# A change to a kernel

A Trainium2 kernel in Tile for eight cores. Each change is traced through the code before it is run; then its result is given, and at the end why.

## The inputs

From the reference program:

~~~python
D_MODEL = 2048
BATCH = 1
SEQ = 512
DEPTH = 1
HEAD_DIM = 128
N_HEADS = D_MODEL // HEAD_DIM
N_HEADS_A = N_HEADS // 2
N_HEADS_B = N_HEADS - N_HEADS_A
WIDTH_A = N_HEADS_A * HEAD_DIM
WIDTH_B = N_HEADS_B * HEAD_DIM
DIL_CONFIGS = ((128, 1), (512, 4), (2048, 16))
DIL_BLOCK = 128
NSA_KV_GROUPS = 2
NSA_HPG = N_HEADS_B // NSA_KV_GROUPS
KV_WIDTH_B = NSA_KV_GROUPS * HEAD_DIM
CMP_BLOCK = 32
CMP_STRIDE = 16
CMP_HIDDEN = 2 * HEAD_DIM
SEL_BLOCK = 64
SEL_TOP_N = 16
SEL_FORCED_LOCAL = 2
SEL_Q_CHUNK = 64
FORCE_BONUS = 1.0e3
WIN_SIZE = 512
WIN_BLOCK = 128
N_GATES = 3
FFN_HIDDEN = -(-(8 * D_MODEL) // (3 * 256)) * 256
RMS_EPS = 1e-6
NEG_INF = -1e30
COL_SIZES = (WIDTH_A, WIDTH_A, WIDTH_A,
             WIDTH_B,
             KV_WIDTH_B, KV_WIDTH_B,
             KV_WIDTH_B, KV_WIDTH_B,
             KV_WIDTH_B, KV_WIDTH_B,
             N_HEADS_B * N_GATES)
P_IN = sum(COL_SIZES)
kernel_name = "hybrid_dilated_nsa_swiglu_block"
def setup_float32(seed: int = 0) -> dict:
    key = jax.random.key(0)
    ks = jax.random.split(key, 20)
    f32 = jnp.float32
    nrm = lambda k, shape, fan_in: jax.random.normal(k, shape, f32) * (fan_in ** -0.5)
    gain = lambda k, shape: 1.0 + 0.02 * jax.random.normal(k, shape, f32)
    return {
        "x": jax.random.normal(ks[0], (BATCH, SEQ, D_MODEL), f32),
        "norm1_g": gain(ks[1], (DEPTH, D_MODEL)),
        "w_in": nrm(ks[2], (DEPTH, D_MODEL, P_IN), D_MODEL),
        "cmp_pe_k": 0.1 * jax.random.normal(ks[3], (DEPTH, CMP_BLOCK, HEAD_DIM), f32),
        "cmp_w1_k": nrm(ks[4], (DEPTH, CMP_BLOCK * HEAD_DIM, CMP_HIDDEN), CMP_BLOCK * HEAD_DIM),
        "cmp_w2_k": nrm(ks[5], (DEPTH, CMP_HIDDEN, HEAD_DIM), CMP_HIDDEN),
        "cmp_pe_v": 0.1 * jax.random.normal(ks[6], (DEPTH, CMP_BLOCK, HEAD_DIM), f32),
        "cmp_w1_v": nrm(ks[7], (DEPTH, CMP_BLOCK * HEAD_DIM, CMP_HIDDEN), CMP_BLOCK * HEAD_DIM),
        "cmp_w2_v": nrm(ks[8], (DEPTH, CMP_HIDDEN, HEAD_DIM), CMP_HIDDEN),
        "grp_norm_a": gain(ks[9], (DEPTH, WIDTH_A)),
        "grp_norm_b": gain(ks[10], (DEPTH, WIDTH_B)),
        "w_out": nrm(ks[11], (DEPTH, WIDTH_A + WIDTH_B, D_MODEL), WIDTH_A + WIDTH_B),
        "norm2_g": gain(ks[12], (DEPTH, D_MODEL)),
        "w_gate": nrm(ks[13], (DEPTH, D_MODEL, FFN_HIDDEN), D_MODEL),
        "w_up": nrm(ks[14], (DEPTH, D_MODEL, FFN_HIDDEN), D_MODEL),
        "w_down": nrm(ks[15], (DEPTH, FFN_HIDDEN, D_MODEL), FFN_HIDDEN),
        "final_g": gain(ks[16], (D_MODEL,)),
    }
def setup_float32(seed=0):
    import zlib
    import numpy as np
    out = dict(_drawn_inputs(seed))
    spreads = {}
    factors = {'norm1_g': 2.71,
     'cmp_pe_k': 8.0,
     'grp_norm_a': 15.389,
     'grp_norm_b': 15.802,
     'norm2_g': 5.2,
     'final_g': 8.433,
     'cmp_pe_v': 3.109}
    for name, (base, spread) in spreads.items():
        noise = np.random.default_rng([zlib.crc32(name.encode()), seed]).standard_normal(out[name].shape)
        drawn = base * np.exp(spread * noise) if base else spread * noise
        out[name] = __import__('jax').numpy.asarray(drawn.astype(out[name].dtype))
    for name, factor in factors.items():
        out[name] = (out[name] * factor).astype(out[name].dtype)
    return out
def setup_inputs():
    return {k: jnp.asarray(v).astype(jnp.bfloat16) for k, v in setup_float32(0).items()}
~~~

## The kernel

This version passes the check below. Lines that stand in the diff are not repeated here, as marked.

~~~python
import numpy as np
import concourse.bass as bass
from concourse import mybir
from concourse.libnrt import (
    PhysicalAddress,
    get_dma_mask_from_physical,
    logical_to_physical_core_id,
)
BF = mybir.dt.bfloat16
F32 = mybir.dt.float32
ACTF = mybir.ActivationFunctionType
ALU = mybir.AluOpType
AX = mybir.AxisListType
S, D, HD = 512, 2048, 128
FF = 5632
FC = FF // 8
NODE = 128
NEG = -1e30
EPS = 1e-6
SCALE = 1.0 / float(np.sqrt(128.0))
C8 = ("core_a", "core_b", "hbm")
def input_shard_spec():
    return {
        "w_gate": (None, None, C8),
        "w_up": (None, None, C8),
        "w_down": (None, C8, None),
        "w_out": (None, None, C8),
        "norm2_g": (None, C8),
        "grp_norm_a": (None, C8),
        "grp_norm_b": (None, C8),
    }
def _tables():
    i = np.arange(1, 17, dtype=np.float64)
    slopes = np.exp2(-8.0 * i / 16).astype(np.float32).astype(np.float64)
    sa, sb = slopes[0::2], slopes[1::2]
    p = np.arange(128)[:, None]
    j = np.arange(512)[None, :]
    d = p + 384 - j
    mult = ((d >= 0) & (d <= 128)).astype(int) + ((d >= 0) & (d % 4 == 0)) + ((d >= 0) & (d % 16 == 0))
    lnm = np.where(mult > 0, np.log(np.maximum(mult, 1)), 0.0)
    t = np.arange(512).reshape(4, 128).T[:, :, None]
    c = np.arange(31)[None, None, :]
    rel = t - (16 * c + 31)
    out = np.zeros((8, 128, 1024 + 124), np.float32)
    for r in range(8):
        out[r, :, 0:512] = np.where(mult > 0, -sa[r] * d + lnm, NEG)
        out[r, :, 512:1024] = np.where(d >= 0, -sb[r] * d, NEG)
        out[r, :, 1024:] = np.where(rel >= 0, -sb[r] * rel, NEG).reshape(128, 124)
    return out
def _group_plan(node_parity):
    phys_of = [logical_to_physical_core_id(lg, node_parity, trn_type="TRN2") for lg in range(NODE)]
    progs = {}
    for lg, ps in enumerate(phys_of):
        first = lg - lg % 4
        taken, writes = 0, []
        for pd in phys_of[first : first + 4]:
            free = get_dma_mask_from_physical(ps, pd) & ~taken
            mine = [e for e in range(16) if free >> e & 1][:4]
            assert len(mine) == 4
            eng = sum(1 << e for e in mine)
            taken |= eng
            writes.append((pd, eng))
        progs[ps] = (lg % 8, writes)
    return progs
def _group_send(tc, cc, sem, pieces_of_rank):
    plans = {}
    for arm in tc.SwitchCoreId([mybir.EngineType.Pool], n=4 * NODE):
        par = arm.node_id_4 & 1
        if par not in plans:
            plans[par] = _group_plan(par)
        rank, writes = plans[par][arm.pa.phys]
        trs = []
        for pd, eng in writes:
            pa = PhysicalAddress.from_phys(pd)
            pieces = [
                ([src], [bass.Dst(dst, rid=pa.rid, pnc=pa.pnc, write_sem=sem.sem)])
                for src, dst in pieces_of_rank(rank)
            ]
            trs.append(bass.RemoteDMATransfer(dma_engine_mask=eng, pieces=pieces))
        cc.remote_dma_fused(trs)
def kernel(tc, ins, outs):
    nc = tc.nc
    out = outs[0]
    pid = nc.partition_id()
    r4 = pid % 4
    G8 = [list(range(8))]
    v, s, g, te = nc.vector, nc.scalar, nc.gpsimd, nc.tensor
# ... lines 88 to 99 stand in the diff
        T = lambda name, shape, dt=BF: cst.tile(shape, dt, name=name)
        O = lambda name, shape, off, dt=BF: ovl.tile(shape, dt, name=name, offset=off)
        xt = [O(f"xt{i}", [128, D], 40960 + 4096 * i) for i in range(4)]
        ident = T("ident", [128, 128], F32)
        identb = T("identb", [128, 128])
        ones32 = T("ones32", [128, 128], F32)
        vecs = T("vecs", [128, 128])
# ... lines 107 to 168 stand in the diff
        v.memset(mhalf[:], -0.5)
        onesb = T("onesb", [128, 4])
        v.memset(onesb[:], 0.0)
        v.memset(onesb[:, 0:1], 1.0)
        v.memset(onesb[:, 3:4], 1.0)
        sel16 = T("sel16", [16, 2])
        v.tensor_copy(sel16[:, :], ident[0:16, 0:16].rearrange("p (r a) -> p a r", a=2)[:, :, 0])
        for r in range(1, 8):
            v.tensor_tensor(sel16[:], sel16[:], ident[0:16, 2 * r : 2 * r + 2], op=ALU.add)
        vps = ptp.tile([128, 1024], BF, tag="tp")
# ... lines 179 to 195 stand in the diff
            def bcast(dst, src, **kw):
                sem = take()
                dst = dst[:, :] if dst in fall else dst[:]
                n = cc.remote_dma_broadcast_einops(dst, src, remote_sem=sem, **kw)
                cc.wait_inc(sem, n, acquire=[dst])
            def rsqrt_cols(dst, src, mul, n):
                tmp = wk.tile([128, 8], F32, tag="rsq")
                v.tensor_scalar(tmp[:, 0:n], src, mul, EPS, op0=ALU.mult, op1=ALU.add)
                g.tensor_tensor(dst, tmp[:, 0:n], mhalf[:, 0:n], op=ALU.pow)
            def bcast_cols(dst, cols, n):
                ps = ptp.tile([128, 512], F32, tag="tp")
                for i in range(n):
                    dg = wk.tile([128, 128], F32, tag="dg32")
                    v.tensor_scalar(dg[:], ident[:], cols[:, i : i + 1], None, op0=ALU.mult)
                    te.matmul(ps[:, 128 * i : 128 * i + 128], ones32[:], dg[:], start=True, stop=True)
                v.tensor_copy(dst, ps[:, 0 : 128 * n])
            xT = O("xT", [128, 16, S], 24576)
            ssq = T("ssq", [128, 4], F32)
            rstd = T("rstd", [128, 4], F32)
            rbc = T("rbc", [128, S], F32)
            junk = O("junk", [128, D], 65536)
            junk2 = T("junk2", [128, 256])
            kvT = T("kvT", [128, S])
            kaT, qaT, qbT = T("kaT", [128, S]), T("qaT", [128, S]), T("qbT", [128, S])
# ... lines 220 to 226 stand in the diff
                        ps = ptp.tile([128, 8, 128], BF, tag="tp")
                        for j in range(8):
                            k = 8 * q + j
                            te.transpose(ps[:, j, :], xt[i][:, 128 * k : 128 * k + 128], identb[:])
                        v.tensor_tensor(
                            xT[:, 8 * q : 8 * q + 8, 128 * i : 128 * i + 128],
                            ps[:],
                            vc[:, 8 * q : 8 * q + 8].unsqueeze(2).to_broadcast([128, 8, 128]),
# ... lines 235 to 251 stand in the diff
                        te.matmul(ps[:, 0:195], xT[:, k, 128 * i : 128 * i + 128], wt[:, k, 0:195], start=k == 0, stop=k == 15)
                    rc = rstd[:, i : i + 1]
                    s.activation(vsw[:, i, :], ps[:, 128:192], ACTF.Copy, scale=rc)
                    s.activation(vA[:, i, :], ps[:, 0:128], ACTF.Copy, scale=rc)
                    gx = wk.tile([128, 3], F32, tag="gx")
                    v.tensor_scalar(gx[:], ps[:, 192:195], rc, 0.5, op0=ALU.mult, op1=ALU.mult)
# ... lines 258 to 325 stand in the diff
                dg = wk.tile([128, 128], BF, tag="dgb")
                if gate is None:
                    v.tensor_scalar(dg[:], identb[:], ri[:], None, op0=ALU.mult)
# ... lines 329 to 337 stand in the diff
                pt = ptp.tile([128, 512], F32, tag="tp")
# ... lines 339 to 383 stand in the diff
            def out_half(h):
                for ii in range(2):
                    i = 2 * h + ii
                    cs = slice(128 * ii, 128 * ii + 128)
                    pss = pac.tile([128, 512], F32, tag="acc")
                    te.matmul(pss[:, 0:2], ssall[h][:, cs], sel16[:], start=True, stop=True)
                    ro = wk.tile([128, 2], F32, tag="ro")
                    rsqrt_cols(ro[:], pss[:, 0:2], 1.0 / 1024, 2)
                    pab = []
                    for a in range(2):
                        ps = pmm.tile([128, 512], F32, tag="mm")
                        for r in range(8):
                            te.matmul(ps[:, 0:256], oall[h][:, r, a, cs], wo[:, 8 * a + r, :], start=r == 0, stop=r == 7)
                        pab.append(ps)
                    hh = hres[:, i, :]
                    v.scalar_tensor_tensor(hh, pab[0][:, 0:256], ro[:, 0:1], xown[:, i, :], op0=ALU.mult, op1=ALU.add)
                    v.scalar_tensor_tensor(hh, pab[1][:, 0:256], ro[:, 1:2], hh, op0=ALU.mult, op1=ALU.add)
                    s.activation(junk2[:], hh, ACTF.Square, accum_out=s2send[h][:, ii : ii + 1])
                    hb = wk.tile([128, 256], BF, tag="hb")
                    v.tensor_copy(hb[:], hh)
                    pt = ptp.tile([128, 1024], BF, tag="tp")
                    for j in range(2):
                        te.transpose(pt[:, 128 * j : 128 * j + 128], hb[:, 128 * j : 128 * j + 128], identb[:])
                        v.tensor_scalar(hsend[h][:, j, cs], pt[:, 128 * j : 128 * j + 128], vc[:, 16 + j : 17 + j], None, op0=ALU.mult)
                bcast(hall[h], hsend[h][:], repeat="R p a f -> S p R a f")
                bcast(s2all[h], s2send[h][:], repeat="R p a -> S p R a")
            actT = O("actT", [128, 6, S], 57344)
            def ffn_half(h):
                hs = slice(256 * h, 256 * h + 256)
                s2 = wk.tile([128, 2], F32, tag="s2")
                v.tensor_reduce(s2[:], s2all[h][:].rearrange("p r a -> p a r"), axis=AX.X, op=ALU.add)
                r2 = wk.tile([128, 2], F32, tag="r2")
                rsqrt_cols(r2[:], s2[:], 1.0 / D, 2)
                rb = O(f"rb{h}", [128, 256], 69632 + 1024 * h, F32)
                bcast_cols(rb[:], r2, 2)
                def proj(c0):
                    ps = pmm.tile([128, 512], F32, tag="mm")
# ... lines 421 to 444 stand in the diff
                    ps = pmm.tile([128, 512], F32, tag="mm")
                    for k in range(6):
                        kk = 128 if k < 5 else 64
                        te.matmul(
                            ps[:], actT[0:kk, k, 128 * i : 128 * i + 128], wdn[0:kk, k, 512 * c : 512 * c + 512],
                            start=k == 0, stop=k == 5,
                        )
                    if c % 2:
                        s.copy(pb[:, 512 * c : 512 * c + 512], ps[:])
                    else:
                        v.tensor_copy(pb[:, 512 * c : 512 * c + 512], ps[:])
# ... lines 456 to 462 stand in the diff
                s.activation(junk2[:], ps[:, 0:256], ACTF.Square, accum_out=sq[:])
                p1 = pac.tile([128, 512], F32, tag="acc")
# ... lines 465 to 482 stand in the diff
~~~

## The check

Each version is built for the chip and then run in the instruction-level simulator with its race detector on. The run must end, and the outputs must be finite and agree with the reference within bounds. A version can fail by a data race, a semaphore race, a deadlock, NaN or inf, wrong values, a read of memory that it has not written, or a refusal by the build. The simulator fills memory that was never written with NaN and refuses most reads of bytes that still belong to an earlier tile. Tile gives a tile its slot at its first write; tiles of one tag take their slots in the order in which the code first writes them, while other ready work may be reordered; a deadlock over slots is found when the kernel is built.

## Change 1, to the kernel above

~~~diff
--- before.py
+++ after.py
@@ -88,12 +88,14 @@
     tabs_d = nc.inline_tensor(_tables(), "biastabs")
     ident_d = nc.inline_tensor(np.eye(128, dtype=np.float32), "ident32")
     bo = np.kron(np.eye(16), np.ones((8, 8))).astype(np.float32)
+    sel8_d = nc.inline_tensor(np.tile(np.eye(8, dtype=np.float32), (1, 16)), "sel8")
     blk_d = nc.inline_tensor(bo, "blockones")
     with (
         tc.sbuf_pool(name="cst", bufs=1) as cst,
         tc.sbuf_pool(name="ovl", bufs=1) as ovl,
         tc.sbuf_pool(name="wk", bufs=3) as wk,
-        tc.psum_pool(name="pmm", bufs=4) as pmm,
+        tc.psum_pool(name="pmm", bufs=2) as pmm,
+        tc.psum_pool(name="psc", bufs=2) as psc,
         tc.psum_pool(name="ptp", bufs=2) as ptp,
         tc.psum_pool(name="pac", bufs=2) as pac,
     ):
@@ -107,62 +109,78 @@
         wd = O("wd", [128, 16, 512], 0)
         wt = O("wt", [128, 16, 196], 16384)
         tabs = T("tabs", [128, 1148], F32)
-        w1k, w1v = O("w1k", [128, 32, 64], 57344), O("w1v", [128, 32, 64], 61440)
+        w1k, w1v = O("w1k", [128, 8, 256], 57344), O("w1v", [128, 8, 256], 61440)
         w2k, w2v = T("w2k", [128, 2, 128]), T("w2v", [128, 2, 128])
         wo = T("wo", [128, 16, 256])
         wgu = [O("wgu0", [128, 4, 2 * FC], 40960)] + [T(f"wgu{i}", [128, 4, 2 * FC]) for i in range(1, 4)]
         wdn = O("wdn", [128, 6, D], 0)
         xown = T("xown", [128, 4, 256])
-        gf = T("gf", [128, 256])
+        gf = O("gf", [128, 256], 64768)
+        gf8 = O("gf8", [8, 256], 63488)
+        sel8 = O("sel8", [8, 128], 64000, F32)
+        sel8b = O("sel8b", [8, 128], 64512)
         blk = T("blk", [128, 128], F32)
         x2 = ins["x"][0]
         w_in = ins["w_in"][0].rearrange("(k p) c -> p k c", p=128)
         sy = nc.sync
+        flow = []
+        def ld(dst, src, depth=3):
+            inst = sy.dma_start(out=dst, in_=src)
+            if len(flow) >= depth:
+                tc.add_manual_dep(
+                    inst.ins,
+                    flow[-depth].ins.name,
+                    mybir.DependencyInfo(mybir.DependencyClass.Sync, mybir.DependencyReason.DATA),
+                    reason="bounded prefetch queue",
+                )
+            flow.append(inst)
         def wcol(dst, off, n):
-            sy.dma_start(out=dst, in_=w_in[:, :, bass.ds(off, n)])
-        sy.dma_start(out=xt[0][:], in_=x2[0:128, :])
+            ld(dst, w_in[:, :, bass.ds(off, n)])
+        ld(xt[0][:], x2[0:128, :])
         s.dma_start(out=ident[:], in_=ident_d[:, :])
-        sy.dma_start(out=xt[1][:], in_=x2[128:256, :])
         g.memset(vecs[:], 0.0)
         s.dma_start(out=vecs[0:16, :], in_=ins["norm1_g"][0].rearrange("(k p) -> k p", p=128))
-        s.dma_start(out=vecs[16:18, :], in_=ins["norm2_g"][0].rearrange("(k p) -> k p", p=128))
-        s.dma_start(out=vecs[18:19, :], in_=ins["grp_norm_a"][0:1, :])
-        s.dma_start(out=vecs[19:20, :], in_=ins["grp_norm_b"][0:1, :])
-        s.dma_start(out=vecs[32:64, :], in_=ins["cmp_pe_k"][0])
-        s.dma_start(out=vecs[64:96, :], in_=ins["cmp_pe_v"][0])
-        for t, off in enumerate((4096, 4352, 4608, 5120)):
-            wcol(wd[:, :, 32 * t : 32 * t + 32], pid * 32 + off, 32)
-        sy.dma_start(out=xt[2][:], in_=x2[256:384, :])
-        sy.dma_start(out=xt[3][:], in_=x2[384:512, :])
-        wcol(wt[:, :, 128:160], pid * 32 + 4864, 32)
-        wcol(wt[:, :, 160:192], pid * 32 + 5376, 32)
+        ld(xt[1][:], x2[128:256, :])
+        g.dma_start(out=vecs[16:18, :], in_=ins["norm2_g"][0].rearrange("(k p) -> k p", p=128))
+        g.dma_start(out=vecs[18:19, :], in_=ins["grp_norm_a"][0:1, :])
+        g.dma_start(out=vecs[19:20, :], in_=ins["grp_norm_b"][0:1, :])
+        g.dma_start(out=vecs[32:64, :], in_=ins["cmp_pe_k"][0])
+        g.dma_start(out=vecs[64:96, :], in_=ins["cmp_pe_v"][0])
+        hi3 = (r4 + 1) // 4
+        g128 = (pid // 4) * 128
+        wcol(wd[:, :, 0:128], r4 * 256 + hi3 * 256 + g128 + 4096, 128)
+        ld(xt[2][:], x2[256:384, :])
+        ld(xt[3][:], x2[384:512, :])
+        r2 = r4 // 2
+        wcol(wt[:, :, 128:192], r2 * 384 + r4 * 64 + g128 + 4864, 64)
         wcol(wt[:, :, 192:195], pid * 3 + 5632, 3)
         wcol(wt[:, :, 0:128], pid * 128 + 2048, 128)
         wcol(wd[:, :, 128:256], pid * 128 + 1024, 128)
         wcol(wd[:, :, 256:384], pid * 128, 128)
+        ld(tabs[:], tabs_d[bass.ds(pid, 1), :, :].squeeze(0))
         wcol(wd[:, :, 384:512], pid * 128 + 3072, 128)
-        sy.dma_start(out=tabs[:], in_=tabs_d[bass.ds(pid, 1), :, :].squeeze(0))
         for w1, nm in ((w1k, "cmp_w1_k"), (w1v, "cmp_w1_v")):
-            sy.dma_start(out=w1[:], in_=ins[nm][0].rearrange("(l p) c -> p l c", p=128)[:, :, bass.ds(r4 * 64, 64)])
+            ld(w1[:], ins[nm][0].rearrange("(l p) c -> p l c", p=128)[:, bass.ds(r4 * 8, 8), :])
         for w2, nm in ((w2k, "cmp_w2_k"), (w2v, "cmp_w2_v")):
-            sy.dma_start(out=w2[:], in_=ins[nm][0].rearrange("(j p) c -> p j c", p=128))
-        for i in range(4):
-            sy.dma_start(out=xown[:, i, :], in_=x2[128 * i : 128 * i + 128, bass.ds(pid * 256, 256)])
-        sy.dma_start(out=wo[:], in_=ins["w_out"][0].rearrange("(k p) c -> p k c", p=128))
+            ld(w2[:], ins[nm][0].rearrange("(j p) c -> p j c", p=128))
+        wov = ins["w_out"][0].rearrange("(k p) c -> p k c", p=128)
+        for k in (0, 8):
+            ld(wo[:, k : k + 8, :], wov[:, k : k + 8, :], 2)
+        ld(xown[:], x2.rearrange("(i p) c -> p i c", p=128)[:, :, bass.ds(pid * 256, 256)], 2)
         wgv = ins["w_gate"][0].rearrange("(k p) c -> p k c", p=128)
         wuv = ins["w_up"][0].rearrange("(k p) c -> p k c", p=128)
         for k in range(0, 16, 4):
-            sy.dma_start(out=wgu[k // 4][:, :, 0:704], in_=wgv[:, k : k + 4, :])
-            sy.dma_start(out=wgu[k // 4][:, :, 704:768], in_=wuv[:, k : k + 4, 640:704])
-            sy.dma_start(out=wgu[k // 4][:, :, 768:1408], in_=wuv[:, k : k + 4, 0:640])
-        sy.dma_start(out=blk[:], in_=blk_d[:, :])
+            ld(wgu[k // 4][:, :, 0:704], wgv[:, k : k + 4, :], 2)
+            ld(wgu[k // 4][:, :, 704:768], wuv[:, k : k + 4, 640:704], 2)
+            ld(wgu[k // 4][:, :, 768:1408], wuv[:, k : k + 4, 0:640], 2)
+        ld(blk[:], blk_d[:, :], 2)
         gfv = ins["final_g"].rearrange("(f n) -> f n", f=8)
-        for t in range(16):
-            g.dma_start(out=gf[8 * t : 8 * t + 8, :], in_=gfv)
+        ld(gf8[:], gfv, 2)
+        ld(sel8[:], sel8_d[:, :], 2)
         wdv = ins["w_down"][0]
         for j in range(5):
-            sy.dma_start(out=wdn[:, j, :], in_=wdv[128 * j : 128 * j + 128, :])
-        sy.dma_start(out=wdn[0:64, 5, :], in_=wdv[640:704, :])
+            ld(wdn[:, j, :], wdv[128 * j : 128 * j + 128, :], 2)
+        ld(wdn[0:64, 5, :], wdv[640:704, :], 2)
         v.tensor_copy(identb[:], ident[:])
         v.memset(ones32[:], 1.0)
         mhalf = T("mhalf", [128, 8], F32)
@@ -179,17 +197,18 @@
         te.transpose(vps[:, 0:128], vecs[:], identb[:])
         vc = T("vc", [128, 128], F32)
         v.tensor_copy(vc[:], vps[:, 0:128])
-        kT = [T(f"kT{t}", [128, S]) for t in range(4)]
+        kT = [T(f"kT{t}", [128, 528]) for t in range(4)]
         vS, vW = T("vS", [128, 4, 128]), T("vW", [128, 4, 128])
-        hkr, hvr = T("hkr", [128, 2, 32]), T("hvr", [128, 2, 32])
+        NB = (15, 16)
+        hpr = [T(f"hpr{h}", [128, 4, 4 * NB[h]], F32) for h in range(2)]
         oall = [T(f"oall{h}", [128, 8, 2, 256]) for h in range(2)]
         ssall = [T(f"ssall{h}", [16, 256]) for h in range(2)]
         hall = [T(f"hall{h}", [128, 8, 2, 256]) for h in range(2)]
         s2all = [T(f"s2all{h}", [128, 8, 2], F32) for h in range(2)]
         prec = [T(f"prec{t}", [128, 8, 256]) for t in range(4)]
         fall = [nc.dram_tensor(f"fall{t}", [1024, 256], BF) for t in range(4)]
-        shared = kT + [vS, vW, hkr, hvr] + oall + ssall + hall + s2all + prec + fall
-        with tc.collective(replica_groups=G8, shared_outs=[b[:, :] if b in fall else b[:] for b in shared], sems=19) as cc:
+        shared = kT + [vS, vW] + hpr + oall + ssall + hall + s2all + prec + fall
+        with tc.collective(replica_groups=G8, shared_outs=[b[:, :] if b in fall else b[:] for b in shared], sems=20) as cc:
             sems = list(cc.sems)
             def take():
                 return sems.pop(0)
@@ -220,7 +239,7 @@
             vA = T("vA", [128, 4, 128])
             vsw = T("vsw", [128, 4, 64])
             gates = T("gates", [128, 4, 3], F32)
-            def in_half(h):
+            def in_norm(h):
                 for i in (2 * h, 2 * h + 1):
                     s.activation(junk[:], xt[i][:], ACTF.Square, accum_out=ssq[:, i : i + 1])
                     for q in range(2):
@@ -235,17 +254,17 @@
                             op=ALU.mult,
                         )
                 rsqrt_cols(rstd[:, 2 * h : 2 * h + 2], ssq[:, 2 * h : 2 * h + 2], 1.0 / D, 2)
+                bcast_cols(rbc[:, 256 * h : 256 * h + 256], rstd[:, 2 * h : 2 * h + 2], 2)
+            def dmaj(h, j, dst, scl):
                 hs = slice(256 * h, 256 * h + 256)
-                bcast_cols(rbc[:, hs], rstd[:, 2 * h : 2 * h + 2], 2)
-                def dmaj(j, dst, scl):
-                    ps = pmm.tile([128, 512], F32, tag="mm")
-                    for k in range(16):
-                        te.matmul(ps[:, 0:256], wd[:, k, 128 * j : 128 * j + 128], xT[:, k, hs], start=k == 0, stop=k == 15)
-                    if scl is None:
-                        v.tensor_tensor(dst[:, hs], ps[:, 0:256], rbc[:, hs], op=ALU.mult)
-                    else:
-                        v.scalar_tensor_tensor(dst[:, hs], ps[:, 0:256], scl, rbc[:, hs], op0=ALU.mult, op1=ALU.mult)
-                dmaj(0, kvT, None)
+                ps = pmm.tile([128, 512], F32, tag="mm")
+                for k in range(16):
+                    te.matmul(ps[:, 0:256], wd[:, k, 128 * j : 128 * j + 128], xT[:, k, hs], start=k == 0, stop=k == 15)
+                if scl is None:
+                    v.tensor_tensor(dst[:, hs], ps[:, 0:256], rbc[:, hs], op=ALU.mult)
+                else:
+                    v.scalar_tensor_tensor(dst[:, hs], ps[:, 0:256], scl, rbc[:, hs], op0=ALU.mult, op1=ALU.mult)
+            def tok(h):
                 for i in (2 * h, 2 * h + 1):
                     ps = pmm.tile([128, 512], F32, tag="mm")
                     for k in range(16):
@@ -258,68 +277,70 @@
                     gt = wk.tile([128, 3], F32, tag="gt")
                     s.activation(gt[:], gx[:], ACTF.Tanh)
                     v.tensor_scalar(gates[:, i, :], gt[:], 0.5, 0.5, op0=ALU.mult, op1=ALU.add)
+            def send_kv(h):
+                hs = slice(256 * h, 256 * h + 256)
                 sem = take()
                 def pieces(rank):
                     r = rank % 4
-                    pc = [(kvT[32 * t : 32 * t + 32, hs], kT[t][32 * r : 32 * r + 32, hs]) for t in range(4)]
+                    pc = [(kvT[:, hs], kT[r][:, hs])]
+                    dst = (vS, vW)[r // 2]
+                    c = 64 * (r % 2)
                     for i in (2 * h, 2 * h + 1):
-                        for t, dst in enumerate((vS, vW)):
-                            pc.append((vsw[:, i, 32 * t : 32 * t + 32], dst[:, i, 32 * r : 32 * r + 32]))
+                        pc.append((vsw[:, i, :], dst[:, i, c : c + 64]))
                     return pc
                 _group_send(tc, cc, sem, pieces)
-                cc.wait_inc(sem, 16, acquire=[t[:, hs] for t in kT] + [t[:, 2 * h : 2 * h + 2, :] for t in (vS, vW)])
-                dmaj(1, kaT, None)
-                dmaj(2, qaT, SCALE)
-                dmaj(3, qbT, SCALE)
-            in_half(0)
-            in_half(1)
+                cc.wait_inc(
+                    sem, 16, acquire=[t[:, hs] for t in kT] + [t[:, 2 * h : 2 * h + 2, :] for t in (vS, vW)], expected_ns=2500
+                )
             kcmp = T("kcmp", [128, 31])
-            vcmp = T("vcmp", [31, 128])
-            hk, hv = T("hk", [64, 32]), T("hv", [64, 32])
-            v.memset(hk[:], 0.0)
-            v.memset(hv[:], 0.0)
-            for t, (w1, hh) in enumerate(((w1k, hk), (w1v, hv))):
-                kp = O(f"kp{t}", [128, 32, 31], 69632 + 2048 * t)
-                c0 = 32 + 32 * t
-                for l0 in (0, 16):
-                    src = kT[t][:, l0 : l0 + 496].rearrange("p (c l) -> p l c", l=16)
-                    v.tensor_tensor(
-                        kp[:, l0 : l0 + 16, :], src,
-                        vc[:, c0 + l0 : c0 + l0 + 16].unsqueeze(2).to_broadcast([128, 16, 31]), op=ALU.add,
-                    )
+            vcmp = [T("vcmp0", [15, 128]), T("vcmp1", [31, 128])]
+            hh = T("hh", [128, 2, 2, 31])
+            def compress(h):
+                nb, c0 = NB[h], 15 * h
+                kp = O(f"kp{h}", [128, 2, 8, 16], 69632 + 512 * h)
                 ps = pac.tile([128, 512], F32, tag="acc")
-                for l in range(32):
-                    te.matmul(ps[0:64, 0:31], w1[:, l, :], kp[:, l, :], start=l == 0, stop=l == 31)
-                th = wk.tile([64, 31], F32, tag="th")
-                s.activation(th[:], ps[0:64, 0:31], ACTF.Tanh, scale=0.5)
-                v.tensor_scalar(th[:], th[:], 0.5, 0.5, op0=ALU.mult, op1=ALU.add)
-                v.tensor_tensor(hh[:, 0:31], ps[0:64, 0:31], th[:], op=ALU.mult)
-            sem = take()
-            def hpieces(rank):
-                r = rank % 4
-                o = 64 * (r % 2)
-                return [(hk[:], hkr[o : o + 64, r // 2, :]), (hv[:], hvr[o : o + 64, r // 2, :])]
-            _group_send(tc, cc, sem, hpieces)
-            cc.wait_inc(sem, 16, acquire=[hkr[:], hvr[:]])
-            ps = pac.tile([128, 512], F32, tag="acc")
-            for j in range(2):
-                te.matmul(ps[:, 0:31], w2k[:, j, :], hkr[:, j, 0:31], start=j == 0, stop=j == 1)
-            s.copy(kcmp[:], ps[:, 0:31])
-            ps = pac.tile([128, 512], F32, tag="acc")
-            for j in range(2):
-                te.matmul(ps[0:31, 0:128], hvr[:, j, 0:31], w2v[:, j, :], start=j == 0, stop=j == 1)
-            s.copy(vcmp[:], ps[0:31, 0:128])
-            def soft(sps, n, tab, gate, clampmax):
+                for t, w1 in enumerate((w1k, w1v)):
+                    src = kT[t][:, bass.ds(r4 * 8 + 16 * c0, 16 * nb)].rearrange("p (c l) -> p l c", l=16)[:, 0:8, :]
+                    pe = vc[:, bass.ds(r4 * 8 + 32 + 32 * t, 8)].unsqueeze(2).to_broadcast([128, 8, nb])
+                    v.tensor_tensor(kp[:, t, :, 0:nb], src, pe, op=ALU.add)
+                    for j in range(2):
+                        o = (2 * t + j) * nb
+                        for l in range(8):
+                            te.matmul(
+                                ps[:, o : o + nb], w1[:, l, 128 * j : 128 * j + 128], kp[:, t, l, 0:nb], start=l == 0, stop=l == 7
+                            )
+                hs = O(f"hs{h}", [128, 4 * nb], 70656 + 256 * h, F32)
+                v.tensor_copy(hs[:], ps[:, 0 : 4 * nb])
+                sem = take()
+                _group_send(tc, cc, sem, lambda rank: [(hs[:], hpr[h][:, rank % 4, :])])
+                cc.wait_inc(sem, 16, acquire=[hpr[h][:]], expected_ns=2500)
+                hx = wk.tile([128, 64], F32, tag="hx")
+                v.tensor_reduce(hx[:, 0 : 4 * nb], hpr[h][:].rearrange("p r f -> p f r"), axis=AX.X, op=ALU.add)
+                th = wk.tile([128, 64], F32, tag="th")
+                s.activation(th[:, 0 : 4 * nb], hx[:, 0 : 4 * nb], ACTF.Tanh, scale=0.5)
+                v.tensor_scalar(th[:, 0 : 4 * nb], th[:, 0 : 4 * nb], 0.5, 0.5, op0=ALU.mult, op1=ALU.add)
+                v.tensor_tensor(
+                    hh[:, :, :, c0 : c0 + nb],
+                    hx[:, 0 : 4 * nb].rearrange("p (t j c) -> p t j c", t=2, j=2),
+                    th[:, 0 : 4 * nb].rearrange("p (t j c) -> p t j c", t=2, j=2),
+                    op=ALU.mult,
+                )
+                ps = pac.tile([128, 512], F32, tag="acc")
+                for j in range(2):
+                    te.matmul(ps[:, 0:nb], w2k[:, j, :], hh[:, 0, j, c0 : c0 + nb], start=j == 0, stop=j == 1)
+                n = c0 + nb
+                for j in range(2):
+                    te.matmul(ps[0:n, 128:256], hh[:, 1, j, 0:n], w2v[:, j, :], start=j == 0, stop=j == 1)
+                s.copy(kcmp[:, c0 : c0 + nb], ps[:, 0:nb])
+                s.copy(vcmp[h][:], ps[0:n, 128:256])
+            def soft(sps, n, tab, gate, floor):
                 sb = wk.tile([128, 512], F32, tag="sb")
-                v.tensor_tensor(sb[:, 0:n], sps, tab, op=ALU.add)
                 nm = wk.tile([128, 1], F32, tag="nm")
-                v.tensor_reduce(nm[:], sb[:, 0:n], axis=AX.X, op=ALU.max, negate=True)
-                if clampmax:
-                    v.tensor_scalar(nm[:], nm[:], 1e20, None, op0=ALU.min)
+                v.tensor_tensor_reduce(sb[:, 0:n], sps, tab, -1.0, 1e20 if floor else 3e38, ALU.add, ALU.min, nm[:])
                 pb = wk.tile([128, 512], BF, tag="pb")
                 rs = wk.tile([128, 1], F32, tag="rs")
-                s.activation(pb[:, 0:n], sb[:, 0:n], ACTF.Exp, bias=nm[:], accum_out=rs[:])
-                if clampmax:
+                s.activation(pb[:, 0:n], sb[:, 0:n], ACTF.Exp, bias=nm[:], scale=-1.0, accum_out=rs[:])
+                if floor:
                     v.tensor_scalar(rs[:], rs[:], 1e-30, None, op0=ALU.max)
                 ri = wk.tile([128, 1], F32, tag="ri")
                 v.reciprocal(ri[:], rs[:])
@@ -329,9 +350,9 @@
                 else:
                     v.tensor_scalar(dg[:], identb[:], ri[:], gate, op0=ALU.mult, op1=ALU.mult)
                 return pb, dg
-            def attn(i, qT, kTt, tab0, gate, vf, ops, first, last, ev):
+            def attn(i, qT, kTt, tab0, gate, vf, ops, first, last):
                 n = 128 * (i + 1)
-                sps = pmm.tile([128, 512], F32, tag="mm")
+                sps = psc.tile([128, 512], F32, tag="sc")
                 te.matmul(sps[:, 0:n], qT[:, 128 * i : 128 * i + 128], kTt[:, 0:n], start=True, stop=True)
                 t0 = tab0 + 384 - 128 * i
                 pb, dg = soft(sps[:, 0:n], n, tabs[:, t0 : t0 + n], gate, False)
@@ -339,45 +360,47 @@
                 for kb in range(i + 1):
                     te.matmul(pt[:, 128 * kb : 128 * kb + 128], pb[:, 128 * kb : 128 * kb + 128], dg[:], start=True, stop=True)
                 ptb = wk.tile([128, 512], BF, tag="ptb")
-                if ev:
-                    s.copy(ptb[:, 0:n], pt[:, 0:n])
-                else:
-                    v.tensor_copy(ptb[:, 0:n], pt[:, 0:n])
+                s.copy(ptb[:, 0:n], pt[:, 0:n])
                 for kb in range(i + 1):
                     te.matmul(ops, vf(kb), ptb[:, 128 * kb : 128 * kb + 128], start=first and kb == 0, stop=last and kb == i)
             def attn_cmp(i, ops):
-                sps = pmm.tile([128, 512], F32, tag="mm")
-                te.matmul(sps[:, 0:31], qbT[:, 128 * i : 128 * i + 128], kcmp[:], start=True, stop=True)
-                pb, dg = soft(sps[:, 0:31], 31, tabs[:, 1024 + 31 * i : 1055 + 31 * i], gates[:, i, 0:1], True)
+                nb = 15 if i < 2 else 31
+                sps = psc.tile([128, 512], F32, tag="sc")
+                te.matmul(sps[:, 0:nb], qbT[:, 128 * i : 128 * i + 128], kcmp[:, 0:nb], start=True, stop=True)
+                pb, dg = soft(sps[:, 0:nb], nb, tabs[:, 1024 + 31 * i : 1024 + 31 * i + nb], gates[:, i, 0:1], True)
                 pt = ptp.tile([128, 512], F32, tag="tp")
-                te.matmul(pt[0:31, 0:128], pb[:, 0:31], dg[:], start=True, stop=True)
+                te.matmul(pt[0:nb, 0:128], pb[:, 0:nb], dg[:], start=True, stop=True)
                 ptb = wk.tile([128, 512], BF, tag="ptb")
-                v.tensor_copy(ptb[0:31, 0:128], pt[0:31, 0:128])
-                te.matmul(ops, vcmp[:], ptb[0:31, 0:128], start=False, stop=True)
+                v.tensor_copy(ptb[0:nb, 0:128], pt[0:nb, 0:128])
+                te.matmul(ops, vcmp[i // 2][:], ptb[0:nb, 0:128], start=False, stop=True)
             hres = O("hres", [128, 4, 256], 65536, F32)
             osend = [O(f"osend{h}", [128, 2, 256], 52224 + 1024 * h) for h in range(2)]
             sssend = [T(f"sssend{h}", [2, 256]) for h in range(2)]
             hsend = [O(f"hsend{h}", [128, 2, 256], 54272 + 1024 * h) for h in range(2)]
             s2send = [T(f"s2send{h}", [128, 2], F32) for h in range(2)]
-            def attn_half(h):
-                osq = [wk.tile([128, 256], BF, tag="osq", name=f"osq{h}{a}") for a in range(2)]
+            osq = [[O(f"osq{h}{a}", [128, 256], 56320 + 512 * a) for a in range(2)] for h in range(2)]
+            def evac_o(h, ii, a, o):
+                cs = slice(128 * ii, 128 * ii + 128)
+                s.activation(osq[h][a][:, cs], o, ACTF.Square)
+                v.tensor_scalar(osend[h][:, a, cs], o, vc[:, 18 + a : 19 + a], None, op0=ALU.mult)
+            def attn_a(h):
+                for ii in range(2):
+                    ops = pac.tile([128, 512], F32, tag="acc")
+                    attn(2 * h + ii, qaT, kaT, 0, None, lambda kb: vA[:, kb, :], ops[:, 0:128], True, True)
+                    evac_o(h, ii, 0, ops[:, 0:128])
+            def attn_b(h):
                 for ii in range(2):
                     i = 2 * h + ii
-                    cs = slice(128 * ii, 128 * ii + 128)
-                    for a in range(2):
-                        ops = pac.tile([128, 512], F32, tag="acc")
-                        o = ops[:, 0:128]
-                        if a == 0:
-                            attn(i, qaT, kaT, 0, None, lambda kb: vA[:, kb, :], o, True, True, 1)
-                        else:
-                            attn(i, qbT, kT[2], 512, gates[:, i, 1:2], lambda kb: vS[:, kb, :], o, True, False, 0)
-                            attn(i, qbT, kT[3], 512, gates[:, i, 2:3], lambda kb: vW[:, kb, :], o, False, False, 1)
-                            attn_cmp(i, o)
-                        s.activation(osq[a][:, cs], o, ACTF.Square)
-                        v.tensor_scalar(osend[h][:, a, cs], o, vc[:, 18 + a : 19 + a], None, op0=ALU.mult)
+                    ops = pac.tile([128, 512], F32, tag="acc")
+                    o = ops[:, 0:128]
+                    attn(i, qbT, kT[2], 512, gates[:, i, 1:2], lambda kb: vS[:, kb, :], o, True, False)
+                    attn(i, qbT, kT[3], 512, gates[:, i, 2:3], lambda kb: vW[:, kb, :], o, False, False)
+                    attn_cmp(i, o)
+                    evac_o(h, ii, 1, o)
+            def send_o(h):
                 ps = pac.tile([128, 512], F32, tag="acc")
                 for a in range(2):
-                    te.matmul(ps[0:2, 0:256], onesb[:, 2 * a : 2 * a + 2], osq[a][:], start=a == 0, stop=a == 1)
+                    te.matmul(ps[0:2, 0:256], onesb[:, 2 * a : 2 * a + 2], osq[h][a][:], start=a == 0, stop=a == 1)
                 s.copy(sssend[h][:], ps[0:2, 0:256])
                 bcast(oall[h], osend[h][:], repeat="R p a f -> S p R a f")
                 bcast(ssall[h], sssend[h][:], repeat="R a f -> S (R a) f")
@@ -421,24 +444,24 @@
                     for k in range(16):
                         te.matmul(ps[:, 0:256], wgu[k // 4][:, k % 4, c0 : c0 + 128], hall[h][:, k // 2, k % 2, :], start=k == 0, stop=k == 15)
                     return ps
+                def gate_of(pg, n):
+                    gg = wk.tile([128, 256], F32, tag="sb", name="gg")
+                    v.tensor_tensor(gg[0:n, :], pg[0:n, 0:256], rb[0:n, :], op=ALU.mult)
+                    sg = wk.tile([128, 256], F32, tag="pb", name="sg")
+                    s.activation(sg[0:n, :], gg[0:n, :], ACTF.Tanh, scale=0.5)
+                    v.scalar_tensor_tensor(gg[0:n, :], sg[0:n, :], 1.0, gg[0:n, :], op0=ALU.add, op1=ALU.mult)
+                    return gg
+                def act_of(gg, pu, j, n):
+                    uu = wk.tile([128, 256], F32, tag="ptb", name="uu")
+                    v.scalar_tensor_tensor(uu[0:n, :], pu, 0.5, rb[0:n, :], op0=ALU.mult, op1=ALU.mult)
+                    v.tensor_tensor(actT[0:n, j, hs], gg[0:n, :], uu[0:n, :], op=ALU.mult)
                 for j in range(5):
-                    pg = proj(128 * j)
-                    gg = wk.tile([128, 256], F32, tag="sb")
-                    v.tensor_tensor(gg[:], pg[:, 0:256], rb[:], op=ALU.mult)
-                    sg = wk.tile([128, 256], F32, tag="pb")
-                    s.activation(sg[:], gg[:], ACTF.Silu)
+                    gg = gate_of(proj(128 * j), 128)
                     pu = proj(768 + 128 * j)
-                    uu = wk.tile([128, 256], F32, tag="ptb")
-                    v.tensor_tensor(uu[:], pu[:, 0:256], rb[:], op=ALU.mult)
-                    v.tensor_tensor(actT[:, j, hs], sg[:], uu[:], op=ALU.mult)
+                    act_of(gg, pu[:, 0:256], j, 128)
                 pg = proj(640)
-                gg = wk.tile([128, 256], F32, tag="sb")
-                v.tensor_tensor(gg[0:64, :], pg[0:64, 0:256], rb[0:64, :], op=ALU.mult)
-                sg = wk.tile([128, 256], F32, tag="pb")
-                s.activation(sg[0:64, :], gg[0:64, :], ACTF.Silu)
-                uu = wk.tile([128, 256], F32, tag="ptb")
-                v.tensor_tensor(uu[0:64, :], pg[64:128, 0:256], rb[0:64, :], op=ALU.mult)
-                v.tensor_tensor(actT[0:64, 5, hs], sg[0:64, :], uu[0:64, :], op=ALU.mult)
+                gg = gate_of(pg, 64)
+                act_of(gg, pg[64:128, 0:256], 5, 64)
             def down_tile(i):
                 pb = O(f"pbuf{i}", [128, D], 24576 + 4096 * i)
                 for c in range(4):
@@ -456,7 +479,8 @@
                 own = pb[:, bass.ds(pid * 256, 256)]
                 v.tensor_tensor(own, own, hres[:, i, :], op=ALU.add)
                 bcast(prec[i], pb[:], rearrange="R (S p) (f n) -> S (p f) R n", sizes={"S": 8, "p": 16, "f": 8})
-                ps = pmm.tile([128, 512], F32, tag="mm")
+            def fin_tile(i):
+                ps = psc.tile([128, 512], F32, tag="sc")
                 for r in range(8):
                     te.matmul(ps[:, 0:256], identb[:], prec[i][:, r, :], start=r == 0, stop=r == 7)
                 sq = wk.tile([128, 1], F32, tag="sq")
@@ -465,18 +489,41 @@
                 te.matmul(p1[:, 0:1], blk[:], sq[:], start=True, stop=True)
                 rf = wk.tile([128, 1], F32, tag="rf")
                 rsqrt_cols(rf[:], p1[:, 0:1], 1.0 / D, 1)
-                fs = O(f"fs{i}", [128, 256], 71680 + 512 * i)
+                fs = O(f"fs{i}", [128, 256], 52224 + 512 * i)
                 v.scalar_tensor_tensor(fs[:], ps[:, 0:256], rf[:], gf[:], op0=ALU.mult, op1=ALU.mult)
                 bcast(fall[i], fs[:], repeat="R p n -> S (R p) n")
                 sy.dma_start(
                     out=out[0, 128 * i : 128 * i + 128, :].flatten().rearrange("(a n) -> a n", n=16384),
                     in_=fall[i][:, :].flatten().rearrange("(a n) -> a n", n=16384),
                 )
-            attn_half(0)
-            attn_half(1)
+            def in_first(h):
+                tok(h)
+                send_kv(h)
+                dmaj(h, 1, kaT, None)
+                dmaj(h, 2, qaT, SCALE)
+                attn_a(h)
+                compress(h)
+                dmaj(h, 3, qbT, SCALE)
+                attn_b(h)
+                send_o(h)
+            for h in range(2):
+                in_norm(h)
+                dmaj(h, 0, kvT, None)
+            in_first(0)
+            in_first(1)
             out_half(0)
             out_half(1)
             ffn_half(0)
             ffn_half(1)
-            for i in range(4):
-                down_tile(i)
+            v.tensor_copy(sel8b[:], sel8[:])
+            gps = ptp.tile([128, 512], F32, tag="tp")
+            te.matmul(gps[:, 0:256], sel8b[:], gf8[:], start=True, stop=True)
+            v.tensor_copy(gf[:], gps[:, 0:256])
+            down_tile(0)
+            down_tile(1)
+            fin_tile(0)
+            down_tile(2)
+            fin_tile(1)
+            down_tile(3)
+            fin_tile(2)
+            fin_tile(3)
~~~

### Trace

1. Hunks in order.
   - Constants and pools: `sel8_d` is added. `pmm` drops from 4 to 2 and `psc` gets 2.
   - Tiles: `w1k`/`w1v` are reshaped. `gf` moves into `ovl`, joined by `gf8`, `sel8`, `sel8b`.
   - Loads: `ld` adds manual dependencies. K/V column offsets change, and some `vecs` loads move to the Pool queue.
   - Shared tiles: `kT` widens to 528, `hpr` replaces `hkr`/`hvr`, `sems=20`.
   - Input phase: `in_half` splits into `in_norm`, `dmaj`, `tok`, `send_kv`. Compression becomes `compress(h)` with partial sums.
   - Softmax uses `tensor_tensor_reduce`. Attention splits into `attn_a`, `attn_b`, `send_o`. `osq` moves to `ovl`.
   - FFN: Silu becomes Tanh. `fin_tile` splits off and `fs` moves to 52224.
   - The final call order changes.

2. PSUM: are there eight banks? `pmm` 2 + `psc` 2 + `ptp` 2 + `pac` 2 = 8, each tile 2 KiB. `out_half` keeps two "mm" tiles alive in `pab`, and two slots hold them; the next pair waits for the `scalar_tensor_tensor` reads, which need no later mm tile. In `ffn_half`, `gate_of(proj(...))` consumes pg before pu is needed. The sum fits and nothing cycles.

3. "acc" order per half: attn_a ops0, ops1, compress ps, compress ps, attn_b ops0, ops1, send_o ps. attn_b ops0 stays open until `attn_cmp`, which needs `kcmp` and `vcmp` from the earlier compress tiles. Every dependency points backwards, so no slot deadlock.

4. K columns: `r4 * 256 + hi3 * 256 + g128 + 4096`. r4=0 gives 4096, 1 gives 4352, 2 gives 4608. r4=3 has hi3=1 and gives 5120. These are the four old offsets, and g128 selects the group. V: r4=0 gives 4864, 1 gives 4928, 2 gives 384+128+4864=5376, 3 gives 5440. `send_kv` puts rank r into `kT[r]` and into `(vS, vW)[r // 2]` at column 64*(r%2), which matches. The largest end is 4864+384+192+128+64=5632, inside P_IN=5656.

5. Does `compress` read the unwritten columns 512..527 of `kT`? The slice is `bass.ds(r4 * 8 + 16 * c0, 16 * nb)`. For h=1, r4=3 it starts at 264 and ends at 520, inside 528. Only `[:, 0:8, :]` is kept, so the last column is 264+240+7=511. For h=0, r4=3 the last is 24+224+7=255, inside the half acquired by `send_kv(0)`. A peer's second-half write lands at 256 and up, so it touches other bytes. The padding is for the slice only.

6. Compression values: token 16(c0+c)+8·r4+l pairs with `w1` row block 8·r4+l, from `bass.ds(r4 * 8, 8)`, and with pe column 32+32t+8·r4+l. The four cores cover l=0..31. `hpr[h][:, rank % 4, :]` collects four F32 partials, and the add reduction runs before Tanh. That is linear up to the nonlinearity, so correct. Groups in the shared bank run one after another; a later `start` clears bits, not data, as the Trainium skill's PSUM page says, and no group is reopened.

7. `kp` for nb=15 leaves column 15 unwritten, but the matmul reads `0:nb`. `hh[:, 1, j, 0:n]` with h=1 reads 0..30, of which 0..14 come from h=0 and 15..30 from h=1. `vcmp0` has 15 rows, and `attn_cmp` for i<2 uses nb=15. Block 15 ends at token 271, beyond t=255, so masked anyway. `vcmp[i // 2]` matches.

8. Semaphores: send_kv 2, compress 2, send_o 4, out_half 4, prec 4, fall 4 = 20, equal to `sems=20`. Each `take()` is fresh. The count of 16 is four senders with four engines each, from `[:4]` in the plan; the passing code sent several pieces per transfer under the same 16, so piece count does not enter. Each core sends before its wait in the same order, so no cross-core cycle.

9. Overlay bytes. `w1v` is 61440..65536. `gf8` 63488..64000, `sel8` 64000..64512, `sel8b` 64512..64768, `gf` 64768..65280 lie over it, above `actT`, which ends at 63488. `kp` is 69632..70656 and `hs` reaches 71168, later covered by `rb`. `osq` is 56320..57344, over xt3 and clear of `hsend`, which ends at 56320. `fs` 52224..54272 lies over `osend`, already sent. Tile gives each its place at first write, after the earlier accessors.

10. Could `hs` or `osend` be overwritten while a remote DMA still reads it? `rb1` needs `s2all` from all cores, whose values need their received `hpr`. `fs` needs `prec` from all, which needs `oall` received. Data dependence orders both even beyond Tile's tracking.

11. Does `ld` deadlock? `gf8` waits for the last read of `w1v` in compress(1), and the `wdn` loads wait through `flow[-2]` on gf8 or sel8. Of the loads in `flow`, compress(1) needs only earlier ones. wgu0 waits for xt, freed by in_norm. The edge names an earlier instruction from the new one: an order the queue already has. If the call meant the reverse it would cycle, but the name argument reads as the dependency. No cycle.

12. Softmax: `-1.0, 1e20 if floor else 3e38, ALU.add, ALU.min` read as scale and seed gives sb=-(s+tab) and nm=min(sb)=-max. `Exp` with scale -1 and bias nm gives exp(s+tab-max). A fully masked row has sb=1e30, nm=1e20, exp underflows to 0, and `rs` is floored at 1e-30, so no NaN. One input is in PSUM, one in SBUF, which is legal. The argument order is not stated by the Trainium skill; this is residual risk.

13. FFN: (tanh(g/2)+1)·g times 0.5·u is silu(g)·u. The 64-row tail reads `pg[64:128]` from PSUM and `rb[0:64]` from SBUF: one SBUF tensor input, so not the hanging pair in the VectorE page.

14. `gf`: `sel8[f, m]` is 1 for m%8=f, so row m gets `gf8[m % 8]`, the old layout. bf16 operands have contraction 8 and output [128,256] in one bank. `sel8b` and `gf` are written before fin_tile(0).

15. SBUF: growth is hpr 1984, hh 248, hx 768, th 396, kT 128, vcmp 256. Savings are osq 1536, gf 512, hkr/hvr 256, hk/hv 128, and the overlay top falls by 2048 unless unseen tiles hold it. The net falls by about 700 bytes.

16. `r2` at the top and in `ffn_half`, and `hh` in `out_half`, are separate scopes. Every `attn` call drops `ev`.

17. Weighing: no fault was followed to a failure. The riskiest new access is the rank-dependent `kT` read in compress, closed by `[:, 0:8, :]` ending at 511. What remains open is how the builder takes `tensor_tensor_reduce` and the manual edge. The forecast is a pass.

Verdict before the run: it passes the check (chance of passing: 79 in 100).

### Result

The version passed the check.

## Why change 1 passed

A near version deadlocked:

~~~text
concourse.bass_interp.DeadlockException: Deadlock detected!
Tile osq00_263 (needed by I-955, InstActivation from kernel.py::379) is waiting for a slot of tag 'offset=56320 bytes=512 bufs=1 align_bytes=32' of pool 'ovl' (bufs=1); live tiles on the bytes of that tag's free slots: xt3_125.
Tile ps_980 (needed by I-982, InstMatmult from kernel.py::304) is waiting for a slot of tag 'acc' of pool 'pac' (bufs=2); all of that tag's slots are held by ops_937, ops_957.
Tile wgu0_138 (needed by I-173, InstDMACopy from kernel.py::124) is waiting for a slot of tag 'offset=40960 bytes=11264 bufs=1 align_bytes=32' of pool 'ovl' (bufs=1); live tiles on the bytes of that tag's free slots: xt2_124.
[cut]
~~~

From that version to this one:

~~~diff
--- before.py
+++ after.py
@@ -89,4 +89,5 @@
     ident_d = nc.inline_tensor(np.eye(128, dtype=np.float32), "ident32")
     bo = np.kron(np.eye(16), np.ones((8, 8))).astype(np.float32)
+    sel8_d = nc.inline_tensor(np.tile(np.eye(8, dtype=np.float32), (1, 16)), "sel8")
     blk_d = nc.inline_tensor(bo, "blockones")
     with (
@@ -115,5 +116,8 @@
         wdn = O("wdn", [128, 6, D], 0)
         xown = T("xown", [128, 4, 256])
-        gf = T("gf", [128, 256])
+        gf = O("gf", [128, 256], 64768)
+        gf8 = O("gf8", [8, 256], 63488)
+        sel8 = O("sel8", [8, 128], 64000, F32)
+        sel8b = O("sel8b", [8, 128], 64512)
         blk = T("blk", [128, 128], F32)
         x2 = ins["x"][0]
@@ -172,5 +176,6 @@
         ld(blk[:], blk_d[:, :], 2)
         gfv = ins["final_g"].rearrange("(f n) -> f n", f=8)
-        ld(gf[:].rearrange("(t f) n -> t f n", f=8), gfv.unsqueeze(0).to_broadcast([16, 8, 256]), 2)
+        ld(gf8[:], gfv, 2)
+        ld(sel8[:], sel8_d[:, :], 2)
         wdv = ins["w_down"][0]
         for j in range(5):
@@ -493,6 +498,4 @@
                 )
             def in_first(h):
-                in_norm(h)
-                dmaj(h, 0, kvT, None)
                 tok(h)
                 send_kv(h)
@@ -504,4 +507,7 @@
                 attn_b(h)
                 send_o(h)
+            for h in range(2):
+                in_norm(h)
+                dmaj(h, 0, kvT, None)
             in_first(0)
             in_first(1)
@@ -510,4 +516,8 @@
             ffn_half(0)
             ffn_half(1)
+            v.tensor_copy(sel8b[:], sel8[:])
+            gps = ptp.tile([128, 512], F32, tag="tp")
+            te.matmul(gps[:, 0:256], sel8b[:], gf8[:], start=True, stop=True)
+            v.tensor_copy(gf[:], gps[:, 0:256])
             down_tile(0)
             down_tile(1)
~~~

The easiest break is `osq[0][0]`, placed at byte 56320 inside `xt[3]` (53248 to 57344). Its first write is the Square in `evac_o`, reached from `attn_a(0)`, and it needs `xt[3]` released. The deciding lines are `for h in range(2):` with `in_norm(h)` ahead of `in_first(0)`: both norms are written before any attention, so the last reads of `xt[2]` and `xt[3]` wait for nothing that attention produces.

The near version called `in_norm(h)` inside `in_first(h)`. There `attn_a(0)` preceded `in_norm(1)`, the reader of `xt[2]` and `xt[3]`. The message fits: osq00_263 waits on xt3_125. ops_937 and ops_957, attn_a(0)'s two accumulators by name and by "acc" order, hold both "acc" slots, so ps_980, compress(0)'s first, waits. Without `kcmp`, `attn_cmp` in attn_b(0) cannot write its "tp" tile; in_norm(1)'s "tp" transposes come later in code, so xt3 is never freed. wgu0_138 waits on xt2_124, which only `in_norm(1)` frees.

The rule comes from the check's text: a slot is given at first write, tiles of one tag in code order. The differing gf lines do not appear in the printed part of the message.

The trace in hindsight. Steps 9 and 11 decided it, and only thinly. Step 9 put `osq` "over xt3" and step 11 said "freed by in_norm", but neither asked whether `in_norm(1)` comes before `attn_a(0)` in code; step 3 walked the "acc" tag alone. So the overlay was named but not the slot cycle it risked, the hoisted loop that prevents it was not quoted, and step 17 ranked the `kT` read as the riskiest access instead.

Step 11's "an order the queue already has" is loose: a DMA queue orders starts, not completions, so the `Sync` edge adds a wait for the earlier load, which still makes no cycle. The 20 semaphores, the slice ends 520 and 511, the overlay bytes and the net saving of 700 bytes all recount.

Steps 11 and 12 rested on guesses, the direction of `add_manual_dep` and the arguments of `tensor_tensor_reduce`. The pass settles both for the build and the simulator; the chip was not run.

To carry over. When a tile is placed by offset over an earlier one, check that the earlier tile's last reader, wherever it stands in code, waits for nothing, a tag slot included, that itself waits for the new tile's first write.
